# A change to a kernel

A Trainium2 kernel in raw Bass. Each change is traced through the code before it is run; then its result is given, and at the end why.

## The inputs

From the reference program:

~~~python
D_MODEL = 1024
BATCH = 1
SEQ = 256
DEPTH = 1
PLE_DIM = 256
D_FF = 2816
EPS = 1e-6
ATT_HEADS = 8
ATT_HEAD_DIM = 64
KV_LATENT = 128
IDX_HEADS = 8
IDX_HEAD_DIM = 64
TOPK_MAX = 256
Q_BLOCK = 128
ATT_SCALE = ATT_HEAD_DIM ** -0.5
IDX_W_SCALE = (IDX_HEADS ** -0.5) * (IDX_HEAD_DIM ** -0.5)
REL_BUCKETS = 32
REL_MAX_DIST = 128
HG_HEADS = 4
HG_KEY_DIM = 128
HG_VAL_DIM = 128
CHUNK = 64
ATT_WIDTH = ATT_HEADS * ATT_HEAD_DIM
IDX_Q_WIDTH = IDX_HEADS * IDX_HEAD_DIM
HG_KW = HG_HEADS * HG_KEY_DIM
HG_VW = HG_HEADS * HG_VAL_DIM
IN_SPLITS = (ATT_WIDTH, KV_LATENT, IDX_Q_WIDTH, IDX_HEAD_DIM, IDX_HEADS, HG_KW, HG_KW, HG_VW, HG_VW, D_MODEL, D_MODEL)
N_IN = sum(IN_SPLITS)
SSD_EXPAND = 2
SSD_INNER = SSD_EXPAND * D_MODEL
SSD_HEAD_DIM = 64
SSD_HEADS = SSD_INNER // SSD_HEAD_DIM
SSD_GROUPS = 4
SSD_HPG = SSD_HEADS // SSD_GROUPS
SSD_STATE = 128
SSD_CONV = 4
SSD_XBC = SSD_INNER + 2 * SSD_GROUPS * SSD_STATE
SCONV_DIM = D_MODEL
SCONV_K = 3
IN_DIM = sum(IN_SIZES)
def setup_inputs(seed=0):
    out = dict(first_inputs(seed))
    for name, value in second_inputs(seed + 1).items():
        if name != "x":
            out[name + "_2"] = value
    return out
def setup_inputs(seed=0):
    import zlib
    import numpy as np
    out = dict(_drawn_inputs(seed))
    spreads = {}
    factors = {'kv_norm_g': 3.156,
     'b_gate': 8.0,
     'ffn2_post_g': 3.496,
     'ple_pre_g': 4.611,
     'ssd_conv_b_2': 8.0,
     'd_skip_2': 3.402,
     'ssd_norm_w_2': 3.984,
     'norm_ffn_w_2': 2.725}
    for name, (base, spread) in spreads.items():
        noise = np.random.default_rng([zlib.crc32(name.encode()), seed]).standard_normal(out[name].shape)
        drawn = base * np.exp(spread * noise) if base else spread * noise
        out[name] = __import__('jax').numpy.asarray(drawn.astype(out[name].dtype))
    for name, factor in factors.items():
        out[name] = (out[name] * factor).astype(out[name].dtype)
    return out
~~~

## The kernel

This version passes the check below. Parts that the changes do not touch are left out, as marked.

~~~python
from contextlib import ExitStack
import math
import numpy as np
import concourse.bass as bass
from concourse import mybir
F32 = mybir.dt.float32
F32R = mybir.dt.float32r
U32 = mybir.dt.uint32
ALU = mybir.AluOpType
ACT = mybir.ActivationFunctionType
AX = mybir.AxisListType
P = 128
T = 256
NT = T // P
D = 1024
# ... lines 16 to 19 left out
HEADS, HEAD_DIM, LATENT = 8, 64, 128
# ... lines 21 to 34 left out
RING = 3
# ... lines 36 to 45 left out
BASE = {}
N_UNITS = 0
for _name, _n in PARTS:
    BASE[_name] = N_UNITS
# ... lines 50 to 63 left out
NREL = 384
# ... lines 65 to 67 left out
    at, out = 0, {}
# ... lines 69 to 72 left out
def in_series():
    out = {}
    def add(name, members):
        before = 0
# ... lines 77 to 79 left out
    turned = ["_n0", "_n1", "_m1", "_n2", "_n3", "_n4", "_m2", "_n5"]
# ... lines 81 to 97 left out
def build(nc, stream, small, consts, bgate, posts, xin, pin, out):
    ctx = ExitStack()
    with ctx:
        sems = {}
        series = SERIES
        def S(name):
            name = series.get(name, (name, 0))[0]
            if name not in sems:
                sems[name] = ctx.enter_context(nc.semaphore(name))
            return sems[name]
        def W(name, n):
            return S(name), n + series.get(name, (name, 0))[1]
# ... lines 110 to 117 left out
        post = sb("post", [P, D])
# ... lines 119 to 121 left out
        st = sb("st", [P, 64])
        half = sb("half", [P, 8])
        ps = ctx.enter_context(nc.psum_tensor("ps", [P, 8, 512], F32))
# ... lines 125 to 130 left out
        ident = C("ident")
# ... lines 132 to 134 left out
        def at(phase, name, shape, dt=F32, over=None):
            size = 4 * int(np.prod(shape[1:]))
            off = top.get(phase, 0) if over is None else over
            if over is None:
                top[phase] = off + size
                assert off + size <= room, (phase, name, off + size, room)
            t = nc.alloc_sbuf_tensor_at(f"{phase}_{name}", shape, dt, offset=base + off)
            return t
        def here(phase):
            return top.get(phase, 0)
        def scratch(phase):
            return at(phase, "hn", [P, NT, D])
        hn_f = scratch("f")
        sil = at("f", "sil", [P, NT, FCH])
        prod = at("f", "prod", [P, NT, FCH])
        hTh = at("f", "hTh", [P, 2, T], F32R)
        hTl = at("f", "hTl", [P, 2, T], F32R)
# ... lines 152 to 157 stand in the diff
        hn_m = scratch("m")
        qiT = at("m", "qiT", [P, PAIRS, T])
# ... lines 160 to 168 left out
        ybh = at("m", "ybh", [P, 4, T], F32R)
        ybl = at("m", "ybl", [P, 4, T], F32R)
        yah = at("m", "yah", [P, 4, T], F32R)
        yal = at("m", "yal", [P, 4, T], F32R)
        gates = at("m", "gates", [P, NT, D])
        gates_a = [vv, sgh]
# ... lines 175 to 190 left out
        lg = [nc.alloc_sbuf_tensor_at("m_lg0", [P, HEADS, P], F32, offset=base + qa_at),
              at("m", "lg1", [P, HEADS, T], over=r_at + 2 * 8192)]
        pT = at("m", "pT", [P, NT, HEADS, P], over=r_at + 3 * 8192)
        relu = [hn_m[:, 0, 0:384].rearrange("p (a b) -> p a b", a=3), hn_m[:, 0, 512:896].rearrange("p (a b) -> p a b", a=3)]
        hn_s = scratch("s")
# ... lines 196 to 215 left out
        rscr = nc.dram_tensor("rel_scratch", (HEADS, NREL), F32).ap()
# ... lines 217 to 220 left out
        def _(sp):
# ... lines 222 to 243 left out
            for t in range(NT):
                sp.wait_ge(*W("final_ready", t + 1))
                sp.dma_start(out[t * P:(t + 1) * P, :], hn_f[:, t, :]).then_inc(S("out_written"), 16)
            sp.wait_ge(*W("out_written", 16 * NT))
        @block.gpsimd
        def _(pool):
            count = [0]
            def link(ins):
                count[0] += 1
# ... lines 253 to 261 stand in the diff
                link(pool.tensor_scalar(st[:, a:b], st[:, a:b], f / width, f * EPS, ALU.mult, ALU.add))
                pool.tensor_tensor(st[:, a:b], st[:, a:b], half[:, 0:b - a], ALU.pow).then_inc(S(name), 1)
            def rstd(n, a, scale=1.0):
                for t in range(NT):
# ... lines 266 to 276 stand in the diff
            pool.tensor_tensor(st[:, 8:12], st[:, 8:12], half[:, 0:4], ALU.pow).then_inc(S("rstd_kv"), 1)
            pool.wait_ge(*W("rel_ready", 1))
# ... lines 279 to 281 left out
            src = rscr[:, 0:T]
            src = bass.AP(tensor=src.tensor, offset=src.offset, ap=[[1, P], [NREL, HEADS], [1, T]])
            pool.dma_start(bias[:, :, :], src).then_inc(S("bias_loaded"), 16)
            for t in range(NT):
# ... lines 286 to 301 stand in the diff
            rstd("n6", 0)
        @block.tensor
        def _(pe):
            drained = {}
            def take(banks, by):
                for b in banks:
                    for name, n in drained.get(b, []):
                        pe.wait_ge(*W(name, n))
                    drained[b] = by
                return banks
            def begin(u, reg=None):
                pe.wait_ge(*W("lo_ready", u + 1))
            def three(o, a, b, start, stop, swap=False):
                (ah, al), (bh, bl) = a, b
                pe.matmul(o, ah, bh, start=start, stop=False)
                pe.matmul(o, ah, bl, start=False, stop=False)
                return pe.matmul(o, al, bh, start=False, stop=stop)
            def w(slot, a, b):
                return whi[slot][:, a:b], wlo[slot][:, a:b]
            def acts(hl, k, t=None):
                hi, lo = hl
                if t is None:
# ... lines 324 to 330 stand in the diff
                    if t and early:
                        ins.then_inc(S(early), 1)
                    if t and between:
# ... lines 334 to 339 stand in the diff
                    if n == nk - 1 and bias_row is not None:
# ... lines 341 to 350 stand in the diff
                s = u % RING
                for j in range(2):
                    for k in range(KD):
                        if ready and j == 0:
                            pe.wait_ge(*W(ready, k + 1))
                        c = k * 256 + j * P
                        ins = three(ps[:, bank, j * T:(j + 1) * T], w(s, c, c + P), acts(yT, k), k == 0, k == KD - 1)
                ins.then_inc(S("unit_used"), 1)
            def turn_pair(j, bank, ready, src, name):
                take([bank], [(f"ylo_{name}", 2 * (j + 1))])
                if ready:
                    pe.wait_ge(*W(*ready))
# ... lines 363 to 380 left out
            def turn_half(half_, banks, ready, src, name):
                turn_pair(2 * half_, banks[0], ready, src, name)
                turn_pair(2 * half_ + 1, banks[1], None, src, name)
            def ffn(f):
                u0 = BASE[f"ffn{f}"]
                name = NET_NORM[f]
                acc, gu, tr = [4, 5, 6, 7], [0, 1], 2
                TRN = S(f"tr_done{f}")
                def up(s, half_, banks, between=None):
                    for t in range(NT):
# ... lines 391 to 396 stand in the diff
                    return ins
# ... lines 398 to 403 left out
                def down(s, first, between=None):
# ... lines 405 to 412 left out
                    ins.then_inc(S("unit_used"), 1)
                def last_down(s):
# ... lines 415 to 422 left out
                    ins.then_inc(S("unit_used"), 1)
# ... lines 424 to 426 left out
                def step(c, s0, first, between=None):
# ... lines 428 to 440 left out
                    down((s0 + 2) % RING, first, between)
                halves = {1: [("x_loaded0", 16), ("x_loaded1", 16)], 2: [("h_n2", 2), ("h_n2", 4)],
                          3: [("h_n5", 2), ("h_n5", 4)]}[f]
# ... lines 444 to 450 stand in the diff
                begin(u0 + 1)
                up((u0 + 1) % RING, 1, [4, 6])
                take(gu, [])
                take([tr], [])
                take(acc, [({1: "h_n1", 2: "h_n3", 3: "h_n6"}[f], {1: 2, 2: 4, 3: 2}[f])])
# ... lines 456 to 460 left out
                pe.wait_ge(*W("lo_ready", u0 + FFN_UNITS))
# ... lines 462 to 484 left out
            ins.then_inc(S("unit_used"), 1)
# ... lines 486 to 495 left out
            def level(n):
# ... lines 497 to 505 left out
                bs = take([4, 5], [("level_out", n + 1)])
# ... lines 507 to 532 left out
            banks = {("g_h", 0): ([2, 3], [("gh_out", 2)]), ("gate_b", 0): ([0, 1], [("gate_b_out", 2)]),
                     ("gate_b", 2): ([2, 3], [("gate_b_out", 4)]), ("gate_a", 0): ([6, 7], [("gate_a_out", 2)])}
            for n, (part, m) in enumerate(BETWEEN):
                level(n + 1)
                if m % 2 == 0:
                    bs = take(*banks[part, m])
# ... lines 539 to 553 left out
            def latent_queries(n):
                bs = take([4, 5], [("ql_out", 2 * (n + 1))])
# ... lines 556 to 564 left out
            bs = take([2, 3], [("gate_a_out", 4)])
# ... lines 566 to 568 left out
            for t in range(NT):
# ... lines 570 to 573 left out
                ins.then_inc(S("ybT_done"), 1)
            def logits(qt):
                nk = (qt + 1) * P
                for n in range(4):
                    b = take([4 + n], [("lg_out", 4 * qt + n + 1)])[0]
                    for r in range(2):
                        o, hd = ps[:, b, r * T:r * T + nk], 2 * n + r
                        pe.matmul(o, qlat[:, hd, qt * P:(qt + 1) * P], kvT[:, 0, 0:nk], start=True, stop=False)
                        ins = pe.matmul(o, C("flip"), bias[:, hd, T - nk:T], start=False, stop=True)
# ... lines 583 to 604 stand in the diff
                    for kt in range(qt + 1):
                        ins = pe.matmul(ps[:, b, :], ckvn[:, kt, :],
# ... lines 607 to 612 stand in the diff
                    a = HEAD_DIM * (hd % 2)
# ... lines 614 to 633 stand in the diff
                     {0: (1, [2, 3], ("ma_out", 8), hn_m, "m1")})
            ffn(2)
            u = BASE["ple_proj"]
            begin(u)
# ... lines 638 to 650 stand in the diff
            for part in ("s_c", "s_x", "s_b"):
# ... lines 652 to 654 left out
            for j in range(2):
                bs = take([2 * j, 2 * j + 1], [("gb_out", 2 * (j + 1))])
# ... lines 657 to 665 left out
            ins.then_inc(S("unit_used"), 1)
            for n in range(12):
# ... lines 668 to 676 left out
                elif n >= 4:
                    q, t = (n - 4) // 2, (n - 4) % 2
                    b = take([2 + n % 2], [("xdt_out", n - 3)])[0]
                    pe.wait_ge(*W("xs_ready", 4 * q + 4))
# ... lines 681 to 683 left out
            def sums_ahead(q):
                bs = take([4, 5], [("seg_sub", 8 * (q + 1)), ("cross_exp", 2 * (q + 1))])
# ... lines 686 to 701 left out
            def keys_by_queries(g, b):
                take([b], [("cb_out", 3 * (g + 1))])
# ... lines 704 to 714 stand in the diff
                    sums_ahead(q + 1)
# ... lines 716 to 731 left out
            bs = take([0, 1], [("ga_out", 2)])
# ... lines 733 to 751 left out
        def _(act):
            done = [0]
            count = [0]
            def link(ins):
                count[0] += 1
                ins.then_inc(S("act_chain"), 1)
                act.wait_ge(*W("act_chain", count[0]))
            def hi(u, slot):
                act.activation(whi[slot][:, :], raw[slot][:, :], ACT.Copy).then_inc(S("hi_ready"), 1)
            def through(part, n):
                act.wait_ge(*W("unit_used", BASE[part] + n))
            def ahead(n):
                while done[0] < min(n, N_UNITS):
                    u = done[0]
                    act.wait_ge(*W(f"raw_loaded{u % RING}", 16 * (u // RING + 1)))
                    if u >= RING:
                        act.wait_ge(*W("unit_used", u - RING + 1))
                    hi(u, u % RING)
                    done[0] += 1
            cur = [hn_f]
            def junk(t):
                return cur[0][:, t, :]
            def turned(n, g, banks, halves=(0, 1)):
                for f in range(4 * halves[0], 4 * halves[-1] + 4):
                    if f % 2 == 0:
                        act.wait_ge(*W(f"nT_{n}", f // 2 + 1))
                    src = ps[:, banks[f // 2], (f % 2) * T:(f % 2 + 1) * T]
                    sc = 1.0 if g is None else M(g)[:, f:f + 1]
                    act.activation(yTh[:, f, :], src, ACT.Copy, scale=sc).then_inc(S(f"yhi_{n}"), 1)
            def ffn(f):
                u0 = BASE[f"ffn{f}"]
# ... lines 783 to 819 left out
            def post_sums(part, units, n):
                for t in range(NT):
# ... lines 822 to 825 left out
                    act.activation(junk(t), ps[:, 4 + 2 * t:6 + 2 * t, :].rearrange("p a b -> p (a b)"), ACT.Square,
                                   accum_out=st[:, 2 + t:3 + t]).then_inc(S(f"ss_{n}"), 1)
# ... lines 828 to 844 left out
            act.activation(st[:, 40:48], st[:, 40:48], ACT.Exp).then_inc(S("lb_exp"), 1)
            act.activation(M("a_log"), M("a_log"), ACT.Exp).then_inc(S("alog_exp"), 1)
            def both(t):
                return t.rearrange("p a b -> p (a b)")
            def project(part, name, dst, fn, b):
                for m in range(2):
                    through(part, m + 1)
                    act.activation(both(dst[:, 2 * m:2 * m + 2, :]), ps[:, b + m, :], fn).then_inc(S(f"{name}_out"), 1)
# ... lines 853 to 857 left out
            for t in range(NT):
                through("kv", 1)
                act.activation(hn_m[:, t, 0:LATENT], ps[:, t, 0:LATENT], ACT.Square,
                               accum_out=st[:, 8 + t:9 + t]).then_inc(S("ss_kv"), 1)
                act.activation(hn_m[:, t, LATENT:LATENT + 64], ps[:, t, LATENT:LATENT + 64], ACT.Square,
                               accum_out=st[:, 10 + t:11 + t]).then_inc(S("ss_kv"), 1)
            act.wait_ge(*W("rel_done", 1))
            act.activation(rel8[:, :], ps[0:HEADS, 3, 0:NREL], ACT.Copy).then_inc(S("rel_ready"), 1)
# ... lines 866 to 869 left out
            act.activation(both(kvT[:, :, :]), ps[:, 2, :], ACT.Copy).then_inc(S("kvT_out"), 1)
# ... lines 871 to 878 left out
            for n in range(2):
                for hd in range(4 * n, 4 * n + 4):
                    act.wait_ge(*W("dots_done", hd + 1))
                    if hd >= 2:
                        act.wait_ge(*W("score_acc", 2 * (hd - 1)))
# ... lines 884 to 891 stand in the diff
                if n == 0:
                    through("i_h", 2)
                    for t in range(NT):
                        act.activation(vv[:, t, :], ps[:, t, :], ACT.Copy).then_inc(S("ih_out"), 1)
# ... lines 896 to 904 left out
            for t in range(NT):
                act.wait_ge(*W("hg_o", t + 1))
                act.activation(on[:, t, 512:1024], ps[:, t, :], ACT.Square).then_inc(S("osq_ready"), 1)
# ... lines 908 to 918 left out
            ahead(BASE["gate_a"] + 3 + RING)
            for t in range(NT):
                act.wait_ge(*W("ybT_done", t + 1))
                act.activation(ybh[:, :, t * P:(t + 1) * P], ps[:, 6 + t, :].rearrange("p (a b) -> p a b", a=4),
                               ACT.Copy, scale=M("hg_norm")).then_inc(S("ybh_ready"), 1)
# ... lines 924 to 959 stand in the diff
            ahead(BASE["w_out"] + 4 + RING)
            act.wait_ge(*W("p_loaded", 16))
            act.activation(pTh[:, :, :], praw[:, :, :], ACT.Copy).then_inc(S("pTh_ready"), 1)
# ... lines 963 to 970 left out
            for j in range(2):
                for t in range(NT):
# ... lines 973 to 975 left out
                    else:
                        through("ple_gate", 2 * (j + 1))
                    act.activation(pgate[:, t, j * 512:(j + 1) * 512], ps[:, 4 + 2 * t + j, :], ACT.Sigmoid,
                                   scale=st[:, t:t + 1]).then_inc(S("pg_out"), 1)
                if j == 0:
# ... lines 981 to 987 stand in the diff
            turned("n4", "g_mix2", (0, 1, 2, 3))
            ahead(BASE["ple_gate"] + 4 + RING)
            w3 = M("sconv_w")
            for n in range(4):
                through("s_c", n + 1)
                act.activation(both(cx[:, 2 * n:2 * n + 2, :]), ps[:, 4 + n, :], ACT.Copy).then_inc(S("s_c_out"), 1)
# ... lines 994 to 1016 left out
            def conv_silu(n):
                act.wait_ge(*W("conv_out", 2 * (n + 1)))
                dst = xs[:, 2 * n:2 * n + 2, :] if n < 8 else bc[:, 2 * n - 16:2 * n - 14, :]
                act.activation(both(dst), both(cvt[:, n % 2, :, :]), ACT.Silu).then_inc(S("xs_ready"), 2)
            for n in range(12):
                through("xbc", n + 1)
                if n >= 2:
                    act.wait_ge(*W("xs_ready", 2 * (n - 1)))
# ... lines 1025 to 1087 left out
        def _(dve):
            done = [0]
            count = [0]
            def link(ins):
                count[0] += 1
                ins.then_inc(S("dve_chain"), 1)
                dve.wait_ge(*W("dve_chain", count[0]))
# ... lines 1095 to 1097 left out
            def through(part, n):
                dve.wait_ge(*W("unit_used", BASE[part] + n))
            def ahead(n):
                while done[0] < min(n, N_UNITS):
                    u = done[0]
                    dve.wait_ge(*W("hi_ready", u + 1))
                    lo(u, u % RING)
                    done[0] += 1
# ... lines 1106 to 1110 left out
            def turned(n, g, banks, halves=(0, 1)):
                for f in range(4 * halves[0], 4 * halves[-1] + 4):
                    src = ps[:, banks[f // 2], (f % 2) * T:(f % 2 + 1) * T]
                    if f % 2 == 0:
                        dve.wait_ge(*W(f"yhi_{n}", f + 2))
                    if g is None:
                        ins = dve.tensor_tensor(yTl[:, f, :], src, f32(yTh[:, f, :]), ALU.subtract)
                    else:
                        ins = dve.scalar_tensor_tensor(yTl[:, f, :], src, M(g)[:, f:f + 1], f32(yTh[:, f, :]),
                                                       ALU.mult, ALU.subtract)
                    ins.then_inc(S(f"ylo_{n}"), 1)
            def ffn(f):
                u0 = BASE[f"ffn{f}"]
# ... lines 1124 to 1138 left out
                def step(c, splits):
                    hidden(c)
                    for n in range(RING):
                        if n == 1:
                            gated(2 * c)
                        if n < splits:
                            dve.wait_ge(*W("hi_ready", 3 * c + (u0 + 2 + n + 1)))
                            lo(None, (s0 + n) % RING)
                with dve.Fori(1, NCH - 1) as c:
                    step(c, RING)
# ... lines 1149 to 1169 stand in the diff
            IN_NET = (2, 3, 2, 3)
            ahead(1)
            dve.wait_ge(*W("gains_loaded", 16))
            turned("n0", "g_ffn1", IN_NET, (0,))
# ... lines 1174 to 1179 left out
            link(dve.tensor_tensor(st[:, 36:40], lbr[:, 0, :], lbr[:, 1, :], ALU.max))
            for r in range(2):
# ... lines 1182 to 1188 stand in the diff
            ahead(BASE["f_h"] + 3)
            dve.wait_ge(*W("lb_exp", 1))
            link(dve.tensor_tensor(st[:, 44:48], st[:, 40:44], st[:, 44:48], ALU.add))
            link(dve.reciprocal(st[:, 44:48], st[:, 44:48]))
            link(dve.tensor_tensor(st[:, 40:44], st[:, 40:44], st[:, 44:48], ALU.mult))
# ... lines 1194 to 1199 left out
            dve.tensor_scalar(kf[:, :, :], sg[:, :, :], -1.0, 1.0, ALU.mult, ALU.add).then_inc(S("kf_ready"), 1)
# ... lines 1201 to 1299 left out
            level_out(0)
            dve.wait_ge(*W("score_init", 3))
# ... lines 1302 to 1309 stand in the diff
                    decayed(n + 2)
                if n + 3 <= len(LEVELS) + 1:
# ... lines 1312 to 1318 left out
            for t in range(NT):
                dve.wait_ge(*W("osq_ready", t + 1))
                dve.tensor_reduce(st[:, 16 + 4 * t:20 + 4 * t], on[:, t, 512:1024].rearrange("p (a b) -> p a b", a=HG),
                                  AX.X, ALU.add).then_inc(S("ss_hg"), 1)
# ... lines 1323 to 1335 left out
            for t in range(NT):
                dve.wait_ge(*W("ybh_ready", t + 1))
                v = slice(t * P, (t + 1) * P)
                dve.scalar_tensor_tensor(ybl[:, :, v], ps[:, 6 + t, :].rearrange("p (a b) -> p a b", a=4),
                                         M("hg_norm"), f32(ybh[:, :, v]), ALU.mult, ALU.subtract)\
# ... lines 1341 to 1347 stand in the diff
                    dve.wait_ge(*W("lg_done", 4 * qt + n + 1))
                    src = ps[:, 4 + n, :].rearrange("p (a b) -> p a b", a=2)[:, :, 0:nk]
                    dve.tensor_tensor(lg[qt][:, 2 * n:2 * n + 2, 0:nk], src, sel, ALU.add).then_inc(S("lg_out"), 1)
# ... lines 1351 to 1399 stand in the diff
            dve.tensor_tensor(pTl[:, :, :], praw[:, :, :], f32(pTh[:, :, :]), ALU.subtract).then_inc(S("pT_split"), 1)
# ... lines 1401 to 1407 stand in the diff
            ahead(BASE["ple_gate"] + 2 + RING)
            through("ple_proj", 1)
            for j in range(2):
                for t in range(NT):
                    dve.wait_ge(*W("pg_out", 2 * j + t + 1))
# ... lines 1413 to 1422 stand in the diff
            w3 = M("sconv_w")
# ... lines 1424 to 1517 left out
            def keys_out(g):
                dve.wait_ge(*W("cb_done", g + 1))
                b = 3 if g else 6
                dve.tensor_tensor(cbm[:, g, 0, :], ps[:, b, 0:P], tri, ALU.mult).then_inc(S("cb_out"), 1)
                dve.tensor_copy(cbm[:, g, 1, :], ps[:, b, P:2 * P]).then_inc(S("cb_out"), 1)
                dve.tensor_tensor(cbm[:, g, 2, :], ps[:, b, 2 * P:3 * P], tri, ALU.mult).then_inc(S("cb_out"), 1)
# ... lines 1524 to 1528 left out
            def gated(n):
                dve.wait_ge(*W("zs_ready", n + 1))
# ... lines 1531 to 1537 stand in the diff
                    dve.wait_ge(*W("y_done", q))
# ... lines 1539 to 1544 left out
                                          ALU.subtract, ALU.min).then_inc(S("seg_sub"), 1)
# ... lines 1546 to 1551 stand in the diff
                dve.tensor_tensor(sv, sv, m, ALU.mult).then_inc(S("sc_ready"), 1)
                if q + 1 < GROUPS:
                    keys_out(q + 1)
# ... lines 1555 to 1557 left out
            gated(7)
# ... lines 1559 to 1565 stand in the diff
                for f in range(GT * g, GT * g + GT):
# ... lines 1567 to 1569 left out
            for g in range(GROUPS):
                v = xs[:, GT * g:GT * g + GT, :]
                r = ps[:, 6 + g // 2:7 + g // 2, (g % 2) * T:(g % 2 + 1) * T].to_broadcast([P, GT, T])
# ... lines 1573 to 1580 stand in the diff
                if j:
                    ahead(BASE["ssd_proj"] + 7 + RING)
                    turned("m2", None, (0, 1, 2, 3), (0,))
                for t in range(NT):
                    c = slice(j * 512, (j + 1) * 512)
# ... lines 1586 to 1608 left out
            for t in range(NT):
# ... lines 1610 to 1613 left out
                dve.tensor_tensor(h[:, t, :], h[:, t, :], acc(t), ALU.add).then_inc(S("h_n6"), 1)
            dve.wait_ge(*W("post_loaded", 80))
# ... lines 1616 to 1623 left out
def y_out(dve, S, xs, ps, ds, q):
    for r in range(2):
        f = 2 * q + r
        dve.scalar_tensor_tensor(xs[:, f, :], xs[:, f, :], ds[:, f:f + 1], ps[:, 6 + q % 2, r * T:(r + 1) * T],
                                 ALU.mult, ALU.add).then_inc(S("y_out"), 1)
# ... lines 1629 to 1735 left out
~~~

## The check

Each version is built for the chip and then run in the instruction-level simulator with its race detector on. The run must end, and the outputs must be finite and agree with the reference within bounds. A version can fail by a data race, a semaphore race, a deadlock, NaN or inf, wrong values, a read of memory that it has not written, or a refusal by the build. The simulator fills memory that was never written with NaN and refuses most reads of bytes that still belong to an earlier tile. The race detector takes semaphore waits and drains, with what follows from them, as order. Queue order serves between TensorE's matmuls and transposes, except in the row-tile case below; on another engine it does not order a compute instruction's write after an earlier compute instruction's read, whatever the distance. It also counts as data races, when nothing orders them, two engines on one PSUM bank and 32-partition quadrant, reads included; two matmuls from different row tiles of one tiling mode into one bank and quadrant; and two Pool instructions in which different Q7 cores both read or both write the same 16 partitions, the cores being counted from each operand's start partition. A wait on an engine's compute instruction covers its earlier compute instructions. Most reads of SBUF or PSUM bytes last written under another tensor's name are refused, padding included.

## Change 1, to the kernel above

~~~diff
--- before.py
+++ after.py
@@ -152,6 +152,7 @@
         hTh_last = at("f", "hTh_last", [P, 2, T], F32R)
         hTl_last = at("f", "hTl_last", [P, 2, T], F32R)
         pgate = at("f", "pgate", [P, NT, D])
+        squares = at("f", "squares", [P, NT, D])
         praw = at("f", "praw", [P, 2, T])
         pTh = at("f", "pTh", [P, 2, T], F32R)
         pTl = at("f", "pTl", [P, 2, T], F32R)
@@ -253,9 +254,7 @@
                 ins.then_inc(S("pool_chain"), 1)
                 pool.wait_ge(*W("pool_chain", count[0]))
             link(pool.memset(half[:, :], -0.5))
-            def load_post(n, free):
-                if free is not None:
-                    pool.wait_ge(*W(free[0], free[1]))
+            def load_post(n):
                 pool.dma_start(post[:, :], posts[n:n + 1, :].to_broadcast([P, D])).then_inc(S("post_loaded"), 16)
             def root(name, a, b, width, scale=1.0):
                 f = scale ** -2
@@ -266,11 +265,11 @@
                     pool.wait_ge(*W(f"ss_{n}", t + 1))
                     root(f"rstd_{n}", a + t, a + t + 1, D, scale)
             rstd("n0", 0)
-            load_post(0, None)
+            load_post(0)
             pool.dma_start(bg[:, :], bgate).then_inc(S("bg_loaded"), 16)
             rstd("p0", 2, 0.5)
             rstd("n1", 0)
-            load_post(1, ("h_n1", 2))
+            load_post(1)
             pool.wait_ge(*W("ss_kv", 4))
             link(pool.tensor_scalar(st[:, 8:10], st[:, 8:10], 1.0 / LATENT, EPS, ALU.mult, ALU.add))
             link(pool.tensor_scalar(st[:, 10:12], st[:, 10:12], 1.0 / HEAD_DIM, EPS, ALU.mult, ALU.add))
@@ -286,16 +285,15 @@
                 pool.wait_ge(*W("ss_hg", t + 1))
                 root("rstd_hg", 16 + 4 * t, 20 + 4 * t, HGD)
             rstd("p1", 2)
-            pool.wait_ge(*W("h_n2", 4))
+            rstd("n2", 0)
+            load_post(2)
             pool.dma_start(praw[:, :, :], pin.rearrange("(k p) t -> p k t", p=P)).then_inc(S("p_loaded"), 16)
-            load_post(2, ("h_n2", 4))
-            rstd("n2", 0)
             rstd("p2", 2, 0.5)
-            load_post(3, ("h_n3", 4))
             rstd("n3", 0)
+            load_post(3)
             rstd("p3", 2)
-            load_post(4, ("h_n4", 2))
             rstd("n4", 0)
+            load_post(4)
             pool.wait_ge(*W("ss_ssd", 1))
             root("rstd_ssd", 24, 32, GT * P)
             rstd("n5", 0)
@@ -324,7 +322,7 @@
                     return hi[:, k, :], lo[:, k, :]
                 return hi[:, k, t * P:(t + 1) * P], lo[:, k, t * P:(t + 1) * P]
             yT = (yTh, yTl)
-            def row_unit(u0, n, nk, hl, banks, bias_row=None, early=None, between=None):
+            def row_unit(u0, n, nk, hl, banks, bias_row=None, early=None, between=None, ready=None):
                 begin(u0 + n)
                 s = (u0 + n) % RING
                 for t in range(NT):
@@ -334,6 +332,8 @@
                         between()
                     o = ps[:, banks[t], :]
                     for k in range(4):
+                        if ready and t == 0:
+                            pe.wait_ge(*W(ready, 4 * n + k + 1))
                         last = n == nk - 1 and k == 3
                         ins = three(o, acts(hl, 4 * n + k, t), w(s, k * 512, (k + 1) * 512),
                                     n == 0 and k == 0, last and bias_row is None)
@@ -341,10 +341,8 @@
                         ins = pe.matmul(o, ident[0:4, bias_row:bias_row + 1].to_broadcast([4, P]),
                                         bg[:, :], start=False, stop=True)
                 ins.then_inc(S("unit_used"), 1)
-            def rows(u0, nk, hl, banks, ready=None):
+            def rows(u0, nk, hl, banks):
                 for n in range(nk):
-                    if ready:
-                        pe.wait_ge(*W(ready, 4 * n + 4))
                     row_unit(u0, n, nk, hl, banks)
             def features(u, bank, ready=None):
                 begin(u)
@@ -391,6 +389,8 @@
                         if t and between:
                             between()
                         for k in range(4):
+                            if t == 0 and between:
+                                pe.wait_ge(*W(f"ylo_{name}", k + 1))
                             ins = three(ps[:, banks[t], :], acts(yT, 4 * half_ + k, t), w(s, k * 512, (k + 1) * 512),
                                         half_ == 0 and k == 0, half_ == 1 and k == 3)
                     ins.then_inc(S("unit_used"), 1)
@@ -444,7 +444,6 @@
                 if f < 3:
                     turn_half(0, [2, 3], halves[0], h, name)
                 take([4, 6], [])
-                pe.wait_ge(*W(f"ylo_{name}", 4))
                 begin(u0)
                 up(u0 % RING, 0, [4, 6], lambda: turn_half(1, [2, 3], halves[1], h, name))
                 pe.wait_ge(*W(f"ylo_{name}", KD))
@@ -583,22 +582,14 @@
                     ins.then_inc(S("lg_done"), 1)
             pe.wait_ge(*W("ql_out", 4))
             pe.wait_ge(*W("bias_loaded", 16))
-            for j in range(2):
-                logits(j)
-                if j == 0:
-                    pe.wait_ge(*W("yb_ready", 2))
-                bs = take([2 * j, 2 * j + 1], [("mb_out", 2 * (j + 1))])
-                rows(BASE["br_b"] + j, 1, (ybh, ybl), bs)
-            for qt in range(NT):
-                pe.wait_ge(*W("probs_ready", qt + 1))
-                for n in range(2 * (qt + 1)):
-                    kt, g = n // 2, n % 2
-                    m = 2 * qt + n
-                    b = take([4 + n % 2], [("pT_out", m + 1)])[0]
-                    for r in range(4):
-                        ins = pe.transpose(ps[:, b, r * P:(r + 1) * P], lg[qt][:, 4 * g + r, kt * P:(kt + 1) * P],
-                                           ident)
-                    ins.then_inc(S("pT_done"), 1)
+            def probabilities_turned(m, b):
+                qt = 0 if m < 2 else 1
+                kt, g = (m - 2 * qt) // 2, m % 2
+                take([b], [("pT_out", m + 1)])
+                for r in range(4):
+                    ins = pe.transpose(ps[:, b, r * P:(r + 1) * P], lg[qt][:, 4 * g + r, kt * P:(kt + 1) * P], ident)
+                ins.then_inc(S("pT_done"), 1)
+            def latents(qt):
                 pe.wait_ge(*W("pT_out", 2 + 4 * qt))
                 for g in range(2):
                     b = take([6 + g], [("ol_out", 2 * qt + g + 1)])[0]
@@ -607,6 +598,7 @@
                                         pT[:, kt, 4 * g:4 * g + 4, :].rearrange("p a b -> p (a b)"),
                                         start=(kt == 0), stop=(kt == qt))
                     ins.then_inc(S("ol_done"), 1)
+            def attended(qt):
                 b = take([4], [("ya_ready", qt + 1)])[0]
                 pe.wait_ge(*W("ol_out", 2 * (qt + 1)))
                 for hd in range(HEADS):
@@ -614,20 +606,47 @@
                     ins = pe.matmul(ps[a:a + 64, b, (hd // 2) * P:(hd // 2 + 1) * P],
                                     M("w_uv")[:, hd * 64:(hd + 1) * 64], olat[:, hd, :], start=True, stop=True)
                 ins.then_inc(S("oT_done"), 1)
+            def branch_a(j, t):
+                u = BASE["br_a"] + j
+                if t == 0:
+                    begin(u)
+                for k in range(4):
+                    ins = three(ps[:, 2 * j + t, :], acts((yah, yal), k, t), w(u % RING, k * 512, (k + 1) * 512),
+                                k == 0, k == 3)
+                ins.then_inc(S("unit_used") if t else S("br_a_t0"), 1)
+            logits(0)
+            pe.wait_ge(*W("yb_ready", 2))
+            rows(BASE["br_b"], 1, (ybh, ybl), take([0, 1], [("mb_out", 2)]))
+            logits(1)
+            pe.wait_ge(*W("probs_ready", 1))
+            probabilities_turned(0, 4)
+            probabilities_turned(1, 5)
+            row_unit(BASE["br_b"] + 1, 0, 1, (ybh, ybl), take([2, 3], [("mb_out", 4)]), between=lambda: latents(0))
+            attended(0)
+            take([0], [("ma_out", 6)])
+            take([2], [("ma_out", 8)])
+            pe.wait_ge(*W("ya_ready", 1))
+            for j in range(2):
+                branch_a(j, 0)
+            pe.wait_ge(*W("probs_ready", 2))
+            for m, b in zip(range(2, 6), (4, 5, 1, 3)):
+                probabilities_turned(m, b)
+            latents(1)
+            attended(1)
+            take([1], [("ma_out", 6)])
+            take([3], [("ma_out", 8)])
             pe.wait_ge(*W("ya_ready", 2))
             for j in range(2):
-                bs = take([2 * j, 2 * j + 1], [("ma_out", 4 * (j + 1))])
-                row_unit(BASE["br_a"] + j, 0, 1, (yah, yal), bs,
-                         between=(lambda: turn_half(0, [0, 1], ("ma_out", 4), hn_m, "m1")) if j else None)
+                branch_a(j, 1)
+            turn_half(0, [0, 1], ("ma_out", 6), hn_m, "m1")
             def out_proj(part, nk, hl, by, ready, early=None, turns={}):
                 for j in range(2):
                     for n in range(nk):
                         turn = turns.get(nk * j + n)
                         if n == 0:
                             bs = take([4 + j, 6 + j], [by[j]])
-                        if j == 0 or n == nk - 1:
-                            pe.wait_ge(*W(ready, 4 * n + 4))
                         row_unit(BASE[part] + nk * j, n, nk, hl, bs,
+                                 ready=ready if j == 0 else None,
                                  early=early if j == 1 and n == nk - 1 else None,
                                  between=(lambda: turn_half(*turn)) if turn else None)
             out_proj("w_out", 2, yT, [("h_n2", 4)] * 2, "ylo_m1", "t0_w_out",
@@ -638,13 +657,14 @@
             take([0, 1, 2, 3], [("pm_out", 4)])
             pe.wait_ge(*W("pT_split", 1))
             for t in range(NT):
+                if t:
+                    turn_half(0, [4, 6], ("h_n3", 2), h, "n3")
                 for j in range(2):
                     for k in range(2):
                         c = k * D + j * 512
                         ins = three(ps[:, 2 * t + j, :], acts((pTh, pTl), k, t), w(u % RING, c, c + 512),
                                     k == 0, k == 1)
             ins.then_inc(S("unit_used"), 1)
-            turn_half(0, [4, 6], ("h_n3", 2), h, "n3")
             out_proj("ple_gate", 2, yT, [("pg_out", 2), ("pg_out", 4)], "ylo_n3", "t0_ple_gate",
                      {0: (1, [5, 7], ("h_n3", 4), h, "n3")})
             turn_full(hn_s, "n4")
@@ -704,11 +724,12 @@
                 pe.matmul(ps[:, b, 0:T], bc[:, g, 0:P], bc[:, GROUPS + g, :], start=True, stop=True)
                 pe.matmul(ps[:, b, T:T + P], bc[:, g, P:T], bc[:, GROUPS + g, P:T],
                           start=True, stop=True).then_inc(S("cb_done"), 1)
-            pe.wait_ge(*W("xs_ready", 24))
-            keys_by_queries(0, 6)
             for q in range(8):
                 take([q % 3], [("zs_ready", q + 1)])
                 features(BASE["z"] + q, q % 3)
+                if q == 0:
+                    pe.wait_ge(*W("xs_ready", 24))
+                    keys_by_queries(0, 6)
                 if q + 1 < GROUPS:
                     keys_by_queries(q + 1, 3)
                 if q < 7:
@@ -884,8 +905,8 @@
                     act.activation(both(relu[hd % 2]), ps[:, 6 + hd % 2, 0:3 * P], ACT.Relu)\
                        .then_inc(S("relu_out"), 1)
                 if n == 0:
-                    ahead(BASE["i_h"] + n + 1 + RING)
                     exponential(2)
+            ahead(BASE["i_h"] + 1 + RING)
             for n, (part, m) in enumerate(BETWEEN):
                 if n + 3 <= len(LEVELS) + 1:
                     exponential(n + 3)
@@ -924,36 +945,49 @@
             act.wait_ge(*W("on_ready", 4))
             gate(1, "gate_a", gates_a[1], 2)
             ahead(BASE["gate_a"] + 4 + RING)
-            for qt in range(NT):
+            def exponentials(qt):
                 nk = (qt + 1) * P
                 act.wait_ge(*W("max_ready", qt + 1))
                 for hd in range(HEADS):
                     act.activation(lg[qt][:, hd, 0:nk], lg[qt][:, hd, 0:nk], ACT.Exp,
                                    bias=st[:, MAXIMA[qt] + hd:MAXIMA[qt] + hd + 1],
                                    accum_out=st[:, TOTALS[qt] + hd:TOTALS[qt] + hd + 1]).then_inc(S("exp_ready"), 1)
-                if qt == 0:
-                    ahead(BASE["br_b"] + 1 + RING)
-            for qt in range(NT):
-                for n in range(2 * (qt + 1)):
-                    kt, g = n // 2, n % 2
-                    act.wait_ge(*W("pT_done", 2 * qt + n + 1))
-                    act.activation(both(pT[:, kt, 4 * g:4 * g + 4, :]), ps[:, 4 + n % 2, :], ACT.Copy)\
-                       .then_inc(S("pT_out"), 1)
+            def probabilities_out(m, b):
+                kt, g = (m - (0 if m < 2 else 2)) // 2, m % 2
+                act.wait_ge(*W("pT_done", m + 1))
+                if m == 2:
+                    act.wait_ge(*W("ol_done", 2))
+                act.activation(both(pT[:, kt, 4 * g:4 * g + 4, :]), ps[:, b, :], ACT.Copy).then_inc(S("pT_out"), 1)
+            def latents_out(qt):
                 for g in range(2):
                     act.wait_ge(*W("ol_done", 2 * qt + g + 1))
+                    if qt:
+                        act.wait_ge(*W("oT_done", qt))
                     act.activation(both(olat[:, 4 * g:4 * g + 4, :]), ps[:, 6 + g, :], ACT.Copy)\
                        .then_inc(S("ol_out"), 1)
+            def attended_out(qt):
                 act.wait_ge(*W("oT_done", qt + 1))
                 act.activation(yah[:, :, qt * P:(qt + 1) * P], ps[:, 4, :].rearrange("p (a b) -> p a b", a=4),
                                ACT.Copy).then_inc(S("yah_ready"), 1)
-                if qt == 0:
-                    ahead(BASE["br_b"] + 2 + RING)
+            exponentials(0)
+            ahead(BASE["br_b"] + 1 + RING)
+            probabilities_out(0, 4)
+            probabilities_out(1, 5)
+            latents_out(0)
+            exponentials(1)
+            attended_out(0)
+            ahead(BASE["br_b"] + 2 + RING)
+            for m, b in zip(range(2, 6), (4, 5, 1, 3)):
+                probabilities_out(m, b)
+            latents_out(1)
+            attended_out(1)
             ahead(BASE["br_a"] + 1 + RING)
             turned("m1", None, (0, 1, 2, 3), (0,))
             ahead(BASE["br_a"] + 2 + RING)
             turned("m1", None, (0, 1, 2, 3), (1,))
             ahead(BASE["w_out"] + 3 + RING)
-            cur[0] = hn_f
+            cur[0] = squares
+            act.wait_ge(*W("gained", 2))
             post_sums("w_out", 4, "p1")
             turned("n2", "g_ffn2", IN_NET)
             norm_sums("n2", (4, 4))
@@ -981,7 +1015,7 @@
                     ahead(BASE["ple_gate"] + 3 + RING)
             for t in range(NT):
                 act.wait_ge(*W("pm_out", 3 + t))
-                act.activation(junk(t), pgate[:, t, :], ACT.Square, accum_out=st[:, 2 + t:3 + t])\
+                act.activation(squares[:, t, :], pgate[:, t, :], ACT.Square, accum_out=st[:, 2 + t:3 + t])\
                    .then_inc(S("ss_p3"), 1)
             cur[0] = hn_s
             norm_sums("n4", (1, 2))
@@ -1149,21 +1183,24 @@
                 step(NCH - 1, min(2, N_UNITS - (u0 + FFN_UNITS - 1)))
                 done[0] = u0 + FFN_UNITS + 1
                 hidden(NCH, hTh_last, hTl_last)
-            def post_norm(n, new, src, gain_loaded, by_halves):
-                dve.wait_ge(*W("post_loaded", gain_loaded))
+            def post_norm(n, new, src, by_halves, first=0):
                 def renew(t, c):
                     dve.wait_ge(*W(f"rstd_{n}", t + 1))
                     dve.scalar_tensor_tensor(h[:, t, c], scr[0][:, t, c], st[:, 2 + t:3 + t], h[:, t, c],
                                              ALU.mult, ALU.add).then_inc(S(f"h_{new}"), 1)
                 for t in range(NT):
                     dve.wait_ge(*W(f"ss_{n}", t + 1))
-                    link(dve.tensor_tensor(scr[0][:, t, :], src(t), post[:, :], ALU.mult))
-                    if not by_halves:
+                    if first < D:
+                        link(dve.tensor_tensor(scr[0][:, t, first:], src(t)[:, first:], post[:, first:], ALU.mult))
+                    else:
+                        dve.wait_ge(*W("dve_chain", count[0]))
+                    if by_halves:
+                        renew(t, slice(0, 512))
+                    else:
                         renew(t, slice(0, D))
                 if by_halves:
-                    for j in range(2):
-                        for t in range(NT):
-                            renew(t, slice(j * 512, (j + 1) * 512))
+                    for t in range(NT):
+                        renew(t, slice(512, D))
             def acc(t):
                 return ps[:, 4 + 2 * t:6 + 2 * t, :].rearrange("p a b -> p (a b)")
             scr = [hn_f]
@@ -1182,7 +1219,8 @@
                 dve.tensor_tensor(st[:, 40 + 4 * r:44 + 4 * r], lbr[:, r, :], st[:, 36:40], ALU.subtract)\
                    .then_inc(S("lb_sub"), 1)
             ahead(BASE["f_h"] + 2)
-            post_norm("p0", "n1", acc, 16, False)
+            dve.wait_ge(*W("post_loaded", 16))
+            post_norm("p0", "n1", acc, False)
             scr[0] = hn_m
             normed("n1", hn_m)
             turned("n1", "g_mix", (0, 1, 2, 3))
@@ -1302,8 +1340,7 @@
             for n in range(2):
                 for hd in range(4 * n, 4 * n + 4):
                     scores(hd)
-                if n == 0:
-                    ahead(BASE["i_h"] + n + 1 + RING)
+            ahead(BASE["i_h"] + 1 + RING)
             dve.wait_ge(*W("score_acc", 2 * HEADS))
             for n, (part, m) in enumerate(BETWEEN):
                 if n + 2 <= len(LEVELS) + 1:
@@ -1341,7 +1378,7 @@
                    .then_inc(S("yb_ready"), 1)
             best(1, 3)
             chosen(1)
-            for qt in range(NT):
+            def selected(qt):
                 nk = (qt + 1) * P
                 sel = rivals(qt).rearrange("p (a b) -> p a b", a=1).to_broadcast([P, 2, nk])
                 for n in range(HEADS // 2):
@@ -1351,49 +1388,69 @@
                 dve.wait_ge(*W("lg_out", 4 * (qt + 1)))
                 dve.tensor_reduce(st[:, MAXIMA[qt]:MAXIMA[qt] + 8], lg[qt][:, :, 0:nk], AX.X, ALU.max, negate=True)\
                    .then_inc(S("max_ready"), 1)
-                if qt == 0:
-                    ahead(BASE["gate_a"] + 4 + RING)
-                for t in range(NT):
-                    through("br_b", qt + 1)
-                    c = slice(qt * 512, (qt + 1) * 512)
-                    if qt == 0 and t == 0:
-                        dve.wait_ge(*W("gate_b_out", 4))
-                        dve.wait_ge(*W("ybT_done", 2))
-                    dve.tensor_tensor(hn_m[:, t, c], ps[:, 2 * qt + t, :], gates[:, t, c], ALU.mult)\
-                       .then_inc(S("mb_out"), 1)
+            def probabilities(qt):
+                nk = (qt + 1) * P
                 dve.wait_ge(*W("exp_ready", 8 * (qt + 1)))
                 total = st[:, TOTALS[qt]:TOTALS[qt] + 8]
                 link(dve.reciprocal(total, total))
                 r = total.rearrange("p (a b) -> p a b", b=1).to_broadcast([P, HEADS, nk])
                 dve.tensor_tensor(lg[qt][:, :, 0:nk], lg[qt][:, :, 0:nk], r, ALU.mult).then_inc(S("probs_ready"), 1)
-                if qt == 0:
-                    ahead(BASE["br_b"] + 1 + RING)
-            for qt in range(NT):
+            def branch_b_out(j):
+                through("br_b", j + 1)
+                for t in range(NT):
+                    c = slice(j * 512, (j + 1) * 512)
+                    if j == 0 and t == 0:
+                        dve.wait_ge(*W("gate_b_out", 4))
+                        dve.wait_ge(*W("ybT_done", 2))
+                    dve.tensor_tensor(hn_m[:, t, c], ps[:, 2 * j + t, :], gates[:, t, c], ALU.mult)\
+                       .then_inc(S("mb_out"), 1)
+            def attended_low(qt):
                 dve.wait_ge(*W("yah_ready", qt + 1))
                 q = slice(qt * P, (qt + 1) * P)
                 dve.tensor_tensor(yal[:, :, q], ps[:, 4, :].rearrange("p (a b) -> p a b", a=4), f32(yah[:, :, q]),
                                   ALU.subtract).then_inc(S("ya_ready"), 1)
-                if qt == 0:
-                    ahead(BASE["br_b"] + 2 + RING)
+            def branch_a_out(j, t, n):
+                if t == 0:
+                    dve.wait_ge(*W("br_a_t0", j + 1))
+                else:
+                    through("br_a", j + 1)
+                dve.wait_ge(*W("gate_a_out", 4))
+                c = slice(j * 512, (j + 1) * 512)
+                dve.tensor_tensor(gates_a[j][:, t, :], ps[:, 2 * j + t, :], gates_a[j][:, t, :], ALU.mult)\
+                   .then_inc(S("ma_out"), 1)
+                dve.wait_ge(*W("ma_out", 2 * n + 1))
+                dve.tensor_tensor(hn_m[:, t, c], hn_m[:, t, c], gates_a[j][:, t, :], ALU.add)\
+                   .then_inc(S("ma_out"), 1)
+            selected(0)
+            ahead(BASE["gate_a"] + 4 + RING)
+            probabilities(0)
+            branch_b_out(0)
+            selected(1)
+            ahead(BASE["br_b"] + 1 + RING)
+            branch_b_out(1)
+            attended_low(0)
+            probabilities(1)
+            ahead(BASE["br_b"] + 2 + RING)
+            branch_a_out(0, 0, 0)
+            branch_a_out(1, 0, 1)
+            attended_low(1)
+            branch_a_out(0, 1, 2)
+            turned("m1", None, (0, 1, 2, 3), (0,))
+            branch_a_out(1, 1, 3)
             ahead(BASE["br_a"] + 1 + RING)
-            for j in range(2):
-                if j:
-                    turned("m1", None, (0, 1, 2, 3), (0,))
-                for t in range(NT):
-                    through("br_a", j + 1)
-                    dve.wait_ge(*W("gate_a_out", 4))
-                    c = slice(j * 512, (j + 1) * 512)
-                    n = 2 * (2 * j + t)
-                    dve.tensor_tensor(gates_a[j][:, t, :], ps[:, 2 * j + t, :], gates_a[j][:, t, :], ALU.mult)\
-                       .then_inc(S("ma_out"), 1)
-                    dve.wait_ge(*W("ma_out", n + 1))
-                    dve.tensor_tensor(hn_m[:, t, c], hn_m[:, t, c], gates_a[j][:, t, :], ALU.add)\
-                       .then_inc(S("ma_out"), 1)
-                ahead(BASE["br_a"] + j + 1 + RING)
+            ahead(BASE["br_a"] + 2 + RING)
             turned("m1", None, (0, 1, 2, 3), (1,))
+            ahead(BASE["w_out"] + 2 + RING)
+            scr[0] = hn_f
+            dve.wait_ge(*W("post_loaded", 32))
+            dve.wait_ge(*W("nT_m1", 4))
+            through("w_out", 2)
+            for t in range(NT):
+                dve.tensor_tensor(scr[0][:, t, 0:512], ps[:, 4 + 2 * t, :], post[:, 0:512], ALU.mult)\
+                   .then_inc(S("gained"), 1)
+            dve.wait_ge(*W("gained", 2))
             ahead(BASE["w_out"] + 3 + RING)
-            scr[0] = hn_f
-            post_norm("p1", "n2", acc, 32, True)
+            post_norm("p1", "n2", acc, True, 512)
             turned("n2", "g_ffn2", IN_NET)
             ahead(BASE["w_out"] + 4 + RING)
             dve.wait_ge(*W("pTh_ready", 1))
@@ -1401,7 +1458,8 @@
             dve.wait_ge(*W("rstd_n2", NT))
             ffn(2)
             ahead(BASE["ple_proj"] + 2)
-            post_norm("p2", "n3", acc, 48, True)
+            dve.wait_ge(*W("post_loaded", 48))
+            post_norm("p2", "n3", acc, True)
             turned("n3", "g_ple", (4, 6, 5, 7), (0,))
             ahead(BASE["ple_proj"] + 3)
             turned("n3", "g_ple", (4, 6, 5, 7), (1,))
@@ -1413,10 +1471,14 @@
                     c = slice(j * 512, (j + 1) * 512)
                     dve.tensor_tensor(pgate[:, t, c], pgate[:, t, c], ps[:, 2 * t + j, :], ALU.mult)\
                        .then_inc(S("pm_out"), 1)
+                    dve.wait_ge(*W("post_loaded", 64))
+                    dve.wait_ge(*W("ss_n3", NT))
+                    dve.wait_ge(*W("pm_out", 2 * j + t + 1))
+                    link(dve.tensor_tensor(hn_s[:, t, c], pgate[:, t, c], post[:, c], ALU.mult))
                 if j == 0:
                     ahead(BASE["ple_gate"] + 3 + RING)
-            dve.wait_ge(*W("pm_out", 4))
-            post_norm("p3", "n4", lambda t: pgate[:, t, :], 64, False)
+            scr[0] = hn_s
+            post_norm("p3", "n4", None, False, D)
             normed("n4", hn_s)
             turned("n4", "g_mix2", (0, 1, 2, 3))
             ahead(BASE["ple_gate"] + 4 + RING)
@@ -1531,7 +1593,6 @@
                 dve.wait_ge(*W("y_out", 2 * n + 2))
                 v = xs[:, 2 * n:2 * n + 2, :]
                 dve.tensor_tensor(v, v, zs[:, :, :], ALU.mult).then_inc(S("z_out"), 1)
-            keys_out(0)
             for q in range(8):
                 dve.wait_ge(*W("bc_done", q + 1))
                 if q:
@@ -1546,6 +1607,9 @@
                 if q:
                     y_out(dve, S, xs, ps, ds, q - 1)
                     gated(q - 1)
+                else:
+                    keys_out(0)
+                dve.wait_ge(*W("cb_out", 3 * (q // 2 + 1)))
                 dve.wait_ge(*W("seg_exp", 2 * (q + 1)))
                 m = cbm[:, q // 2:q // 2 + 1, :, :].rearrange("p a b c -> p a (b c)").to_broadcast([P, 4, 3 * P])
                 sv = seg[:, :, :, :].rearrange("p a b c -> p a (b c)")
@@ -1559,7 +1623,7 @@
             ahead(BASE["z"] + 8 + RING)
             dve.wait_ge(*W("ssg_done", GROUPS))
             dve.tensor_copy(st[:, 24:32], ps[:, 3, 0:8]).then_inc(S("ss_ssd"), 1)
-            ahead(BASE["g_a"] + 2 + RING)
+            ahead(BASE["g_a"] + 1 + RING)
             dve.wait_ge(*W("rb_done", 1))
             nw = M("ssd_norm")
             def low_halves(g):
@@ -1573,8 +1637,7 @@
                 dve.tensor_tensor(v, v, r, ALU.mult).then_inc(S("yn_out"), 1)
                 if g:
                     low_halves(g - 1)
-                if g == 2:
-                    ahead(BASE["g_a"] + 3 + RING)
+                    ahead(BASE["g_a"] + g + 1 + RING)
             low_halves(GROUPS - 1)
             ahead(BASE["ssd_proj"] + 4 + RING)
             for j in range(2):
~~~

### Trace

1. The hunks in order:
   - `squares` [P, NT, D] is added to phase f (8192 bytes), which moves `praw`, `pTh`, `pTl`.
   - `load_post` loses its free-waits; Pool's order of loads and `rstd` changes.
   - `row_unit` gains `ready`; `rows` loses it; `up` waits `ylo` per k.
   - PE attention is regrouped over banks 0-7, with new semaphore `br_a_t0`.
   - `out_proj` waits per k; the n3 turn moves inside ple_proj.
   - `keys_by_queries(0, 6)` follows z unit 0.
   - On ACT, the i_h `ahead` moves, attention is regrouped, and `gained` and `squares` are used.
   - On DVE, `post_norm` gains `first`, attention is regrouped, p1's first half is early, p3's product goes to `hn_s`, and `keys_out` and the g_a `ahead` move.

2. `post` reloads. Does load 1 overwrite gains that p0 still reads? `link` completes each read before `renew` raises `h_n1`, and the preceding `rstd("n1", 0)` needs both `ss_n1` sums of the renewed h. Loads 2, 3 and 4 likewise follow n2, n3 and n4. DVE waits 16, 32, 48, 64, 80; each next DMA is issued only after the previous count was consumed, so no foreign completion can fill one.

3. `praw`. ACT waits `p_loaded` 16 after its n2 sums, and Pool needs only those sums. Old m readers have ended by `h_n2` 4. No cycle.

4. `up`. With `between`, t=0 waits `ylo` 1, 2, 3, 4 for k=0..3, replacing the single wait for 4. `turn_half(1)` comes at t=1, and the later wait for KD covers the other half. Clean.

5. `out_proj`. For w_out, unit 0 waits 1..4, turns the second half before t=1, and unit 1 waits 5..8. Column block j=1 is later on the same PE stream, so it is covered. The increments in `low_halves` for ssd_proj are left out; 4n+k+1 fits one per feature.

6. PE attention, qt 0. `logits(0)` takes banks 4-7; br_b unit 0 uses 0, 1. `logits(1)` retakes 4-7 behind `lg_out` 1..4. Turns m=0, 1 take bank 4 after `lg_out` 5 and bank 5 after 6. ACT copies them after `exponentials(0)`. Inside br_b unit 1 on banks 2, 3, `latents(0)` takes 6 and 7 behind `lg_out` 7, 8. DVE supplies those in `selected(1)` before waiting for br_b unit 1. No deadlock here.

7. qt 1. m=2..5 give kt 0, 0, 1, 1 and g 0, 1, 0, 1. Banks: 4 waits `ya_ready` 1, 5 waits `pT_out` 2, 1 waits `mb_out` 2, 3 waits `mb_out` 4. Rewriting `pT` waits `ol_done` 2; rewriting `olat` waits `oT_done` 1. Both write-after-read hazards are closed.

8. Does the earlier `pT` write touch what `selected(1)` still reads? `pT` lies at r_at+24576..32768 and `lg1` at r_at+16384..24576: disjoint. Formerly ACT had passed `max_ready` 2 first; now it writes once `lg_out` 5 is in while DVE reads `rivals(1)`. The address of `rivals` is left out, as is that of `olat` against `ybh`/`ybl`. No printed line shows an overlap, so this stays open.

9. br_a. Both units must be loaded at once: `ahead(BASE["br_b"] + 1 + RING)` reaches index br_b+3, which is br_a+1 if br_a follows br_b. It needs only one use of br_b. The ring of 3 holds both. Bank 0 and bank 2 products raise `br_a_t0` 1 and 2; banks 1 and 3 raise `unit_used`. Banks 1 and 3 are retaken behind `pT_out` 5 and 6.

10. `ma_out`. DVE's order (0,0),(1,0),(0,1),(1,1) gives 2, 4, 6, 8. The first half of `hn_m` is complete at 6, which is the turn's wait; the second at 8. The add waits 2n+1, which also covers the earlier `mb_out` writes of `hn_m`. DVE runs `turned` (0,) before (1,1), while PE has already issued branch (1,1) or can do so before its turn: it issues both t=1 units, then the turn. No cycle.

11. p1. `hn_f` shares bytes with `hn_m`. `nT_m1` 4 ends PE's reads before DVE writes them. DVE reads banks 4, 6 after w_out 2 while PE writes 5, 7. ACT waits `gained` 2 before squaring, so the two readers stay apart; the second half then waits `ss_p1`. `renew` keeps the order of four `h_n2` increments.

12. `squares`. Its bytes under m names have no readers left once `gained` is 2. It is write-only, so a stale name is never read. The space total cannot be formed from the printed lines.

13. ple. The n3 turn takes 4, 6 behind `h_n3` 4 from ffn; DVE reaches that without ple_proj. ple_proj uses banks 0-3.

14. p3. `hn_s` aliases `hn_f`, read by p2's `renew`. `ss_n3` NT follows those reads. All four quarters are linked before `post_norm`, and `first` = D never calls `src`. ACT's n4 junk in `hn_s[:, t]` follows `h_n4` t+1. `normed` then needs `rstd_n4`. Safe.

15. Keys. DVE waits `cb_out` 3, 3, 6, 6, 9, 9, 12, 12. Increments stand at 3, 6, 9, 12 after q=0 (own), 0, 1, 2. Bank 3's reuse at q=1 waits 6. PE's z unit 0 needs `lo_ready`, which does not wait for `keys_out(0)` in printed lines.

16. `ahead` moves. g_a now asks +1, +2, +3, +4; at g=3 it needs `unit_used` g_a+4, which does not involve the remaining low halves if g_a has four units. The i_h load is later, before BETWEEN. ACT's part is left out for both.

17. Shared semaphores. `in_series` is mostly left out. ACT now raises `pT_out` 1 before `exp_ready` 9; if both were members of one series, counts would shift. The printed turned series keeps its order n0, n1, m1, n2. Nothing printed shows such a member.

18. No certain fault is found. The riskiest access is the early `hn_f` write over `hn_m`, closed by `dve.wait_ge(*W("nT_m1", 4))`; the remaining doubt is a race through a hidden overlay in step 8. The version is expected to pass.

Verdict before the run: it passes the check (chance of passing: 71 in 100).

### Result

The version passed the check.

## Why change 1 passed

A near version failed with a data race:

~~~text
RaceCondition: Single-core race (core 0)
READ(s_cbm_98) without proper synchronization with prior op WRITE(s_cbm_98) which is DVE instruction #585, but this READ is only synchronized with DVE instructions through #584.
Prior Instruction I-7619 : DVE TensorTensor wait:S[cb_done]>=1 out=[dt.float32@s_cbm_98_set:[[1536, 128], [1, 128]]] in=[dt.float32@ps_set+3072:[[4096, 128], [1, 128]], dt.float32@cn_set+128:[[2304, 128], [1, 128]]] op=AluOpType.mult  update:S[cb_out]++1
[cut]
~~~

From that version to this one:

~~~diff
--- before.py
+++ after.py
@@ -1610,4 +1610,5 @@
                 else:
                     keys_out(0)
+                dve.wait_ge(*W("cb_out", 3 * (q // 2 + 1)))
                 dve.wait_ge(*W("seg_exp", 2 * (q + 1)))
                 m = cbm[:, q // 2:q // 2 + 1, :, :].rearrange("p a b c -> p a (b c)").to_broadcast([P, 4, 3 * P])
~~~

The easiest place to break was the score product on DVE, which reads `cbm` through `m`. Before the change `keys_out(0)` stood ahead of the loop. Every `seg_sub` of q=0 followed it, so the wait on `seg_exp` 2, likely fed by `seg_sub` (the ACT lines are left out), also covered the three `cbm` writes. The change puts `keys_out(0)` after those `seg_sub` instructions, so `seg_exp` no longer says anything about it. The kept line is `dve.wait_ge(*W("cb_out", 3 * (q // 2 + 1)))`: at q=0 it waits for 3, exactly the increments of `keys_out(0)`.

The near version lacks only that line. Its message names DVE #585, waiting `S[cb_done]>=1` and reading `ps` at element 3072, which is 6 × 512, bank 6: the first write of `keys_out(0)`. The read was ordered only through #584, likely the last `seg_sub`.

The rule comes from the check: waits and drains order DVE accesses, queue order does not. The Trainium skill's page "VectorE: DVE Perf Modes" agrees that the DRAIN does not make a same-engine read-after-write safe. Groups 1 to 3 are written at q=0, 1, 2 and first read at q=2, 4, 6, behind later `seg_sub` instructions, so q=0 is where the line is needed.

On a chip. No chip run of this version is shown, and a pass in the simulator leaves that open.

The trace in hindsight. Step 15 decided the case: its waits 3, 3, 6, 6, 9, 9, 12, 12 against increments 3, 6, 9, 12 recount correctly. It did not say why the new wait is needed, namely that `seg_exp` stopped covering `keys_out(0)`, and step 18 named the `hn_f` write as riskiest instead. One statement is false: step 16 says that ACT's part is left out for both `ahead` moves, but the diff prints the i_h one, where `ahead(BASE["i_h"] + 1 + RING)` moves on ACT too; only the g_a one is left out. Steps 8, 12, 16 and 17 left overlays, space, the ACT part of the g_a `ahead` move and series members open; the pass settles these for the simulator. Steps 5 and 14 rested partly on left-out lines, `low_halves` of ssd_proj and `norm_sums`.

To carry over. When a producer is moved past instructions whose round trip through another engine had ordered it before a same-engine reader, check that the reader has its own wait at the first trip, with the count the producer reaches there.
